# A change to a kernel

A Trainium2 kernel in Tile for eight cores. Each change is traced through the code before it is run; then its result is given, and at the end why.

## The inputs

From the reference program:

~~~python
D_MODEL = 1024
BATCH = 1
SEQ = 1024
DEPTH = 1
GRID_W = 64
CTX_LEN = 256
MLSTM_HEADS = 8
MLSTM_DH = 128
MLSTM_W = MLSTM_HEADS * MLSTM_DH
MLSTM_CHUNK = 64
GLA_HEADS = 4
GLA_DK_HEAD = 128
GLA_DV_HEAD = 256
GLA_DK = GLA_HEADS * GLA_DK_HEAD
GLA_DV = GLA_HEADS * GLA_DV_HEAD
GLA_RANK = 16
GLA_TAU = 16.0
GLA_CHUNK = 16
D_FF = 2816
ALPHA = (2.0 * DEPTH) ** 0.25
BETA = (8.0 * DEPTH) ** -0.25
EPS = 1e-5
SPLITS = (MLSTM_W, MLSTM_W, MLSTM_W, MLSTM_W, 4 * MLSTM_HEADS, GLA_DK, GLA_DK, GLA_DV, GLA_DV, 2 * GLA_RANK, D_MODEL, D_MODEL)
N_IN = sum(SPLITS)
kernel_name = 'hybrid_mlstm_gla_convglu_prefix'
_first_inputs = setup_float32
_narrow_inputs = setup_float32
~~~

The reference program's inputs, by name, type and shape, before any split over the cores:

~~~text
x: bfloat16 [1, 1024, 1024]
c: bfloat16 [1, 1024]
ctx: bfloat16 [1, 256, 1024]
c_ctx: bfloat16 [1024]
w_mod: bfloat16 [1, 1024, 6144]
b_mod: bfloat16 [1, 6144]
w_in: bfloat16 [1, 1024, 9280]
b_in: bfloat16 [1, 9280]
conv_qk: bfloat16 [1, 3, 2048]
gla_gate_w_fwd: bfloat16 [1, 16, 512]
gla_gate_b_fwd: bfloat16 [1, 512]
gla_gate_w_bwd: bfloat16 [1, 16, 512]
gla_gate_b_bwd: bfloat16 [1, 512]
mlstm_norm_g: bfloat16 [1, 1024]
gla_norm_g: bfloat16 [1, 1024]
w_branch_mlstm: bfloat16 [1, 1024, 1024]
w_branch_gla: bfloat16 [1, 1024, 1024]
w_out: bfloat16 [1, 1024, 1024]
ln1_g: bfloat16 [1, 1024]
ln1_b: bfloat16 [1, 1024]
w_up: bfloat16 [1, 1024, 5632]
b_up: bfloat16 [1, 5632]
ffn_conv_w: bfloat16 [1, 3, 3, 2816]
ffn_conv_b: bfloat16 [1, 2816]
w_down: bfloat16 [1, 2816, 1024]
b_down: bfloat16 [1, 1024]
ln2_g: bfloat16 [1, 1024]
ln2_b: bfloat16 [1, 1024]
~~~

## The kernel

This version passes the check below. Parts that the changes do not touch are left out, as marked.

~~~python
import numpy as np
import ml_dtypes
import concourse.bass as bass
from concourse import mybir
from concourse.libnrt import PhysicalAddress, get_dma_mask_from_physical, logical_to_physical_core_id
BF = mybir.dt.bfloat16
F32 = mybir.dt.float32
U8 = mybir.dt.uint8
U16 = mybir.dt.uint16
AF = mybir.ActivationFunctionType
OP = mybir.AluOpType
ALL = [list(range(8))]
ALPHA = 2.0 ** 0.25
EPS = 1e-5
BFNP = ml_dtypes.bfloat16
def input_shard_spec():
    return {}
def _tables():
    eye = np.eye(128, dtype=np.float32)
    rev = eye[::-1].copy()
    s = np.arange(128)[:, None]
    t = np.arange(128)[None, :]
# ... lines 23 to 48 left out
def kernel(tc, ins, outs):
# ... lines 50 to 54 left out
    V, S, G, T, D = nc.vector, nc.scalar, nc.gpsimd, nc.tensor, nc.sync
# ... lines 56 to 62 left out
    dm_d = nc.inline_tensor(dm_np, name="t_dm")
    why = "the index is below 8"
    def lim(v, hi):
        return nc.s_assert_within(v, 0, hi, skip_runtime_bounds_check_because=why)
    pid = D.partition_id()
    dr = D.snap(pid & 1)
# ... lines 69 to 72 left out
    vpid = V.partition_id()
    vdr = V.snap(vpid & 1)
    spid = S.partition_id()
    sdr = S.snap(spid & 1)
    NEUTRAL = (AF.Copy, AF.Identity, AF.Square, AF.Abs)
    ep = {"pre": None, "cur": []}
    nosync = mybir.DependencyInfo(mybir.DependencyClass.NoSync, mybir.DependencyReason.DATA)
    def after(a, b):
        tc.add_manual_dep(a.ins, b.ins.name, nosync, reason="order")
    def epoch(name):
        p = S.preload_act_table_set(name)
        for i in ep["cur"]:
            after(p, i)
        if ep["pre"] is not None:
            after(p, ep["pre"])
        ep["pre"], ep["cur"] = p, []
    def act(out, in_, func, **kw):
        i = S.activation(out=out, in_=in_, func=func, **kw)
        if func not in NEUTRAL:
            after(i, ep["pre"])
            ep["cur"].append(i)
        return i
    from contextlib import ExitStack
    with ExitStack() as es:
        keep = es.enter_context(tc.sbuf_pool(name="keep", bufs=1))
        pp = es.enter_context(tc.psum_pool(name="pp", bufs=1))
        cnt = [0]
        BUFS = {"A": 3, "M": 3, "B": 2}
        stream = ["any"]
        def bank(shape, dt=F32):
            cnt[0] += 1
            t = stream[0] if stream[0] != "any" else "AMBAMBAM"[cnt[0] % 8]
            return pp.tile(shape, dt, tag=t, bufs=BUFS[t], name=f"bank{cnt[0]}")
        def tl(pool, shape, dt, name, **kw):
            return pool.tile(shape, dt, name=name, **kw)
        ph1 = ExitStack()
        p1 = ph1.enter_context(tc.sbuf_pool(name="p1", bufs=1))
        def x2(shape, name, dt=BF):
            return tl(p1, shape, dt, name, tag="xc", bufs=11)
        def w4(shape, name, dt=F32):
            return tl(p1, shape, dt, name, tag="w4", bufs=2)
        def w2(shape, name):
            return tl(p1, shape, BF, name, tag="w2", bufs=6)
        def scr(shape, name):
            return tl(p1, shape, F32, name, tag="scr", bufs=1)
        def chunked(src, n0, n):
            return src[:, n0:n0 + n].rearrange("(k p) n -> p k n", p=128) if isinstance(n0, int) else src[:, bass.ds(n0, n)].rearrange("(k p) n -> p k n", p=128)
        epoch("exp_and_others")
        crows = tl(keep, [16, 128], BF, "crows")
        D.dma_start(out=crows[0:8, :], in_=ins["c"][0, :].rearrange("(k p) -> k p", p=128))
        D.dma_start(out=crows[8:16, :], in_=ins["c_ctx"][:].rearrange("(k p) -> k p", p=128))
# ... lines 124 to 126 left out
        D.dma_start(out=bmr[:], in_=ins["b_mod"][0, :].rearrange("(g h p) -> g h p", h=8, p=128)[:, bass.ds(pid, 1), :].rearrange("g h p -> g (h p)"))
# ... lines 128 to 131 left out
        D.dma_start(out=cb[:, 0:2, :].rearrange("p a f -> p (a f)"), in_=cb_d[:, 0:256])
        ident, jrev = cb[:, 0, :], cb[:, 1, :]
        rmat = tl(keep, [128, 128], BF, "rmat")
        D.dma_start(out=rmat[:], in_=r2_d[bass.ds(dr, 1), :, :].rearrange("a p f -> (a p) f"))
        NV = 420
# ... lines 137 to 140 left out
        D.dma_start(out=wv[:, :, 0:256], in_=chunked(w_in[0], hh * 256 + 5152, 256))
        D.dma_start(out=wv[:, :, 256:384], in_=chunked(w_in[0], pid * 128 + 2048, 128))
        D.dma_start(out=wg32[:], in_=chunked(w_in[0], 4096, 32))
        D.dma_start(out=wv[:, :, 388:420], in_=chunked(w_in[0], 7200, 32))
        for t, o, n, st in ((bg32, 0, 32, 4096), (bv, 0, 256, hh * 256 + 5152), (bv, 256, 128, pid * 128 + 2048), (bv, 388, 32, 7200)):
# ... lines 146 to 157 left out
        D.dma_start(out=gw[0:16, :], in_=ins["gla_gate_w_fwd"][0, :, bass.ds(hh * 128, 128)])
        D.dma_start(out=gw[16:32, :], in_=ins["gla_gate_w_bwd"][0, :, bass.ds(hh * 128, 128)])
        D.dma_start(out=gw[32:33, :], in_=ins["gla_gate_b_fwd"][0:1, bass.ds(hh * 128, 128)])
        D.dma_start(out=gw[33:34, :], in_=ins["gla_gate_b_bwd"][0:1, bass.ds(hh * 128, 128)])
        dmask = tl(p1, [34, 2], F32, "dmask")
        D.dma_start(out=dmask[:], in_=dm_d[bass.ds(dr, 1), :, :].rearrange("a p f -> (a p) f"))
        cf = tl(p1, [128, 3, 128], F32, "cf")
        D.dma_start(out=cf[:].rearrange("p a f -> p (a f)"), in_=cf_d[:, :])
        wqg, wkg = w2([128, 8, 128], "wqg"), w2([128, 8, 128], "wkg")
        for j, wt in ((1, wkg), (0, wqg)):
            D.dma_start(out=wt[:], in_=chunked(w_in[0], hh * 128 + 4128 + 512 * j, 128))
        wq, wk = w2([128, 8, 128], "wq"), w2([128, 8, 128], "wk")
        for j, wt in ((1, wk), (0, wq)):
            D.dma_start(out=wt[:], in_=chunked(w_in[0], pid * 128 + 1024 * j, 128))
        xown = tl(keep, [128, 1024], BF, "xown")
        D.dma_start(out=xown[:], in_=ins["x"][0, bass.ds(pid * 128, 128), :])
# ... lines 174 to 177 left out
        wo = x2([128, 8, 128], "wo")
        def wfull(src, name):
            r = []
            for hf in range(2):
                w = tl(keep, [128, 8, 512], BF, f"{name}{hf}", tag="wst", bufs=5)
                D.dma_start(out=w[:], in_=src[:, hf * 512:(hf + 1) * 512].rearrange("(k p) n -> p k n", p=128))
                r.append(w)
            return r
        D.dma_start(out=wo[:], in_=chunked(w_in[0], pid * 128 + 3072, 128))
# ... lines 187 to 190 left out
        V.scalar_tensor_tensor(out=cs[:, 1, :], in0=cs[:, 0, :], scalar=1.0, in1=crows[:], op0=OP.add, op1=OP.mult)
        csb = tl(keep, [16, 128], BF, "csb")
        V.tensor_scalar(out=csb[:], in0=cs[:, 1, :], scalar1=0.5, scalar2=None, op0=OP.mult)
        ps = bank([128, 2, 8])
        T.matmul(ps[:].rearrange("p a b -> p (a b)"), lhsT=csb[:], rhs=cb[0:16, 0, 0:16], start=True, stop=True)
        sc_t = tl(keep, [128, 2, 8], BF, "sc_t")
        V.tensor_copy(out=sc_t[:], in_=ps[:])
        V.tensor_copy(out=scb[:], in_=sc_t[:, 0, :].rearrange("p (k a) -> p k a", a=1).to_broadcast([128, 8, 128]))
        col = tl(keep, [128, 16], F32, "col")
        ps = bank([128, 6])
        T.matmul(ps[:], lhsT=bmr[:], rhs=cb[0:6, 0, 0:6], start=True, stop=True)
        V.tensor_copy(out=col[:, 0:6], in_=ps[:])
        ps = bank([128, 2, 2])
# ... lines 204 to 207 left out
        V.tensor_scalar(out=mod_my[:, 0, :], in0=ps[:, 0, :], scalar1=col[:, 0:1], scalar2=None, op0=OP.add)
        V.tensor_scalar(out=mod_my[:, 1, :], in0=ps[:, 1, :], scalar1=col[:, 1:2], scalar2=1.0, op0=OP.add, op1=OP.add)
        mod1 = tl(p1, [128, 8, 4], F32, "mod1")
        with tc.collective(replica_groups=ALL, shared_outs=[mod1[:]], sems=1) as cc:
            inc = cc.remote_dma_broadcast_einops(mod1[:], mod_my[:].rearrange("p a b -> p (a b)"), remote_sem=cc.sems[0], repeat="R p f -> S p R f")
            cc.wait_inc(cc.sems[0], inc, acquire=[mod1[:]])
            trig = [i for i in nc.cur_bb.bb.instructions if i.engine == mybir.EngineType.Pool][-1]
        rowf = tl(keep, [12, 384], BF, "rowf")
# ... lines 216 to 243 left out
        gmod = tl(keep, [128, 8, 260], BF, "gmod")
        recv_g = tl(keep, [128, 8, 256], BF, "recv_g")
        recv_m = tl(keep, [128, 8, 128], BF, "recv_m")
        cx = ExitStack()
        cc = cx.enter_context(tc.collective(replica_groups=ALL, shared_outs=[pv[:], pkq[:], gmod[:], recv_g[:], recv_m[:]], sems=4))
# ... lines 249 to 252 left out
        ut = tl(keep, [128, 8, 1280], BF, "ut", tag="ut")
        def transpose8(src, ident_):
            r = []
            for hf in range(2):
                ps = bank([128, 4, 128])
                for i in range(4):
                    k = hf * 4 + i
                    T.matmul(ps[:, i, :], lhsT=src[:, k * 128:(k + 1) * 128], rhs=ident_, start=True, stop=True)
                r.append(ps)
            return r
        AFF = {1: (0, 256, 1), 5: (256, 512, 0), 9: (768, 512, 0)}
# ... lines 264 to 279 left out
        vm = tl(p1, [128, 10, 130], BF, "vm")
        graw = tl(p1, [128, 10, 36], F32, "graw")
        rb = tl(p1, [128, 10, 32], BF, "rb")
        G.memset(vm[:, :, 128:130], 1.0)
        def v_chunk(c):
            o = 0 if c < 6 else 256
            ps = bank([128, NV])
            for k in range(8):
                T.matmul(ps[:, o:NV], lhsT=ut[:, k, c * 128:(c + 1) * 128], rhs=wv[:, k, o:NV], start=(k == 0), stop=(k == 7))
            V.tensor_tensor(out=graw[:, c, :], in0=ps[:, 384:420], in1=bv[:, 384:420], op=OP.add)
            V.tensor_tensor(out=vm[:, c, 0:128], in0=ps[:, 256:384], in1=bv[:, 256:384], op=OP.add)
            if c < 6:
                V.tensor_tensor(out=vg[:, c, :], in0=ps[:, 0:256], in1=bv[:, 0:256], op=OP.add)
        for c in range(6):
            v_chunk(c)
        ps = bank([128, 10])
        T.matmul(ps[:], lhsT=rowa[:], rhs=cb[0:16, 0, 6:16], start=True, stop=True)
        V.tensor_copy(out=col[:, 6:16], in_=ps[:])
        stream[0] = "B"
        qg = tl(p1, [128, 1024], BF, "qg", tag="qg")
        kg = tl(p1, [128, 1280], BF, "kg")
        for wt, dst, j, rng in ((wkg, kg, 1, ((0, 256, 0), (256, 512, 256))), (wqg, qg, 0, ((256, 512, 0),))):
# ... lines 302 to 306 left out
        for arm in tc.SwitchCoreId([mybir.EngineType.Pool], n=128):
# ... lines 308 to 311 left out
            for dst, src in ((pv[:], vg[:, 2:6, :]), (pkq[:, 0, :], kg[:, 256:768]), (pkq[:, 1, :], qg[:, 0:512])):
                cc.remote_dma(dst, src, remote_sem=cc.sems[3], pid=pa.pnc, routing_id=pa.rid, dma_engine_mask=mask)
            cc.wait_inc(cc.sems[3], 3 * get_dma_mask_from_physical(to, mine).bit_count(), acquire=[pv[:], pkq[:]])
        stream[0] = "any"
        for c in range(6, 10):
# ... lines 317 to 320 left out
        G.tensor_copy(out=kg[:, 768:1280], in_=pkq[:, 0, ::-1])
        G.tensor_copy(out=qg[:, 512:1024], in_=pkq[:, 1, ::-1])
        stream[0] = "A"
# ... lines 324 to 326 left out
        V.tensor_scalar(out=gws[:], in0=gw[:], scalar1=dmask[:, 0:1], scalar2=None, op0=OP.mult)
# ... lines 328 to 341 left out
        stream[0] = "M"
# ... lines 343 to 355 left out
        P = 64
# ... lines 357 to 362 left out
        V.tensor_tensor_scan(out=fl[:], data0=ones[0:P, :], data1=lf[:], initial=0.0, op0=OP.mult, op1=OP.subtract)
        al = tl(p1, [P, 128], F32, "al")
        V.tensor_tensor(out=al[:], in0=gps[0][0:P, :], in1=fl[:], op=OP.subtract)
        cm = tl(p1, [P, 128], F32, "cm")
        V.tensor_tensor_scan(out=cm[:], data0=ones[0:P, :], data1=al[:], initial=-1e30, op0=OP.mult, op1=OP.max)
        ps = bank([128, 1])
        T.matmul(ps[0:P, :], lhsT=ltri[0:P, 0:P], rhs=fl[:, 127:128], start=True, stop=True)
        pcol = tl(p1, [P, 4], F32, "pcol")
        V.tensor_copy(out=pcol[:, 0:1], in_=ps[0:P, :])
        V.tensor_tensor(out=pcol[:, 1:2], in0=cm[:, 127:128], in1=pcol[:, 0:1], op=OP.subtract)
        ps = bank([1, 64])
# ... lines 374 to 377 left out
        V.tensor_tensor_scan(out=mr[:, 0, :], data0=mr[:, 3, :], data1=ps[:], initial=-1e30, op0=OP.add, op1=OP.max)
        V.tensor_scalar(out=mr[:, 0, :], in0=mr[:, 0, :], scalar1=0.0, scalar2=None, op0=OP.max)
        V.tensor_copy(out=mr[:, 1, 1:10], in_=mr[:, 0, 0:9])
        V.tensor_copy(out=mr[:, 1, 33:42], in_=mr[:, 0, 32:41])
        V.tensor_tensor(out=mr[:, 2, :], in0=mr[:, 0, :], in1=mr[:, 1, :], op=OP.subtract)
        ps = bank([128, 2])
        T.matmul(ps[0:P, 0:1], lhsT=mr[:, 1, :], rhs=ones[0:1, 0:1], start=True, stop=True)
        T.matmul(ps[0:P, 1:2], lhsT=mr[:, 2, :], rhs=ones[0:1, 0:1], start=True, stop=True)
        V.tensor_copy(out=pcol[:, 2:4], in_=ps[0:P, 0:2])
        bcol = tl(p1, [P, 1], F32, "bcol")
        V.tensor_tensor(out=bcol[:], in0=pcol[:, 0:1], in1=pcol[:, 2:3], op=OP.add)
        ps = bank([128, 64])
# ... lines 390 to 394 left out
        kw = tl(p1, [P, 128], F32, "kw")
# ... lines 396 to 401 left out
        V.tensor_scalar(out=kw[:], in0=ap_[:], scalar1=pcol[:, 3:4], scalar2=None, op0=OP.subtract)
        ps = bank([128, 3, 64])
# ... lines 404 to 413 left out
        V.tensor_copy(out=dhl[0:P, :], in_=dd[:])
        V.tensor_tensor(out=dlo[:], in0=dd[:], in1=dhl[0:P, :], op=OP.subtract)
        V.tensor_copy(out=dhl[64:128, :], in_=dlo[:])
        ahl = tl(p1, [128, 128], BF, "ahl")
        V.tensor_scalar(out=ahl[0:P, :], in0=ap_[:], scalar1=-1.0, scalar2=None, op0=OP.mult)
        V.scalar_tensor_tensor(out=dlo[:], in0=ap_[:], scalar=-1.0, in1=ahl[0:P, :], op0=OP.mult, op1=OP.subtract)
        V.tensor_copy(out=ahl[64:128, :], in_=dlo[:])
# ... lines 421 to 467 left out
        kst = w2([128, 10, 128], "kst")
        def ks_transpose(cs):
            ps = bank([128, 4, 128])
            n = len(cs)
            for i, c in enumerate(cs):
                T.matmul(ps[:, i, :], lhsT=ks[:, c, :], rhs=ident, start=True, stop=True)
            act(kst[:, cs[0]:cs[0] + n, :], ps[:, 0:n, :], AF.Copy)
        def gstate(c):
            ps = bank([128, 256])
            T.matmul(ps[:], lhsT=kst[:, c, :], rhs=vg[:, c, :], start=True, stop=True)
            if c == 0:
                V.tensor_copy(out=sgf[:], in_=ps[:])
            else:
                V.scalar_tensor_tensor(out=sgf[:], in0=sgf[:], scalar=gdec[:, c:c + 1], in1=ps[:], op0=OP.mult, op1=OP.add)
            if c == 0:
                return None
            sb = tl(p1, [128, 256], BF, "sgb", bufs=3)
            G.tensor_copy(out=sb[:], in_=sgf[:])
            return sb
# ... lines 487 to 489 left out
        for grp in range(2):
# ... lines 491 to 535 left out
            for i in range(4):
# ... lines 537 to 545 left out
                if c < 9:
                    sb = gstate(c)
        cc.wait_inc(cc.sems[0], cinc[0], acquire=[gmod[:]])
        cinc.append(cc.remote_dma_broadcast_einops(recv_g[:], stage_g[:], remote_sem=cc.sems[1], rearrange="R p S f -> S p R f"))
        stream[0] = "M"
# ... lines 551 to 625 left out
        side, late = [], {}
        def sides():
            for i in range(3):
                wt = (w_z, w_ga, late.get("gb"))[i]
# ... lines 630 to 656 left out
        gen = sides()
        def fill(n):
            for _ in range(n):
                next(gen, None)
        orders = [list(range(10)), [1, 0] + list(range(9, 1, -1))]
        sfs = [tl(p1, [128, 129], F32, f"sf{d}") for d in range(2)]
        for idx in range(9):
            for d in range(2):
# ... lines 665 to 671 left out
                if idx >= 1:
                    sb = sball[:, d * 8 + idx - 1, :]
                    G.tensor_copy(out=sb[:, 0:129], in_=sf[:])
                    states[d][orders[d][idx + 1]] = sb
            fill(1)
        qs_ = []
        for d in range(2):
            q = x2([128, 1024], f"qs{d}")
            for hf in range(2):
                sl = slice(hf * 512, hf * 512 + 512)
                G.tensor_tensor(out=q[:, sl], in0=qt[:, sl], in1=wbs[d][:, sl], op=OP.mult)
            qs_.append(q)
        pts = [x2([128, 8, 128], f"pt{d}") for d in range(2)]
        for hf in range(2):
            ps = bank([128, 4, 128])
            for i in range(4):
                j = hf * 4 + i
                T.matmul(ps[:, i, :], lhsT=kt[:, 256 + j * 128:384 + j * 128], rhs=qt[:, j * 128:(j + 1) * 128], start=True, stop=True)
            for d in range(2):
                V.tensor_tensor(out=pts[d][:, hf * 4:hf * 4 + 4, :], in0=ps[:], in1=es_[d][:, hf * 4:hf * 4 + 4, :], op=OP.mult)
        cc.wait_inc(cc.sems[1], cinc[1], acquire=[recv_g[:]])
        stage_m = tl(p1, [128, 8, 128], BF, "stage_m", tag="qg")
        hs = w4([128, 8, 128], "hs")
        mv = tl(p1, [128, 8, 2], F32, "mv")
        mh = tl(p1, [128, 8], F32, "mh")
        V.memset(mh[:], -0.5)
        rs = tl(p1, [128, 2, 8], F32, "rs")
        xg = x2([128, 1024], "xg")
        def gla_norm():
            was, stream[0] = stream[0], "A"
            mh1 = late["mh1"] = tl(keep, [128, 4], F32, "mh1")
            V.memset(mh1[:], -0.5)
            gsum = []
            for hf in range(2):
                ps = bank([128, 2, 256])
                T.matmul(ps[:], lhsT=ident, rhs=recv_g[:, 4 * hf:4 * hf + 4:2, :], start=True, stop=False)
                T.matmul(ps[:], lhsT=jrev, rhs=recv_g[:, 4 * hf + 1:4 * hf + 4:2, :], start=False, stop=True)
                gsum.append(ps)
            ss = tl(keep, [128, 4], F32, "ss")
            sq = tl(keep, [128, 256], BF, "sq")
            for h in range(4):
                act(sq[:], gsum[h // 2][:, h % 2, :], AF.Square, accum_out=ss[:, h:h + 1])
            V.tensor_scalar(out=ss[:], in0=ss[:], scalar1=1.0 / 256.0, scalar2=EPS, op0=OP.mult, op1=OP.add)
            G.tensor_tensor(out=ss[:], in0=ss[:], in1=mh1[:], op=OP.pow)
            for h in range(4):
                o = xg[:, h * 256:(h + 1) * 256]
                if h % 2:
                    V.tensor_scalar(out=o, in0=gsum[h // 2][:, h % 2, :], scalar1=ss[:, h:h + 1], scalar2=None, op0=OP.mult)
                else:
                    act(o, gsum[h // 2][:, h % 2, :], AF.Copy, scale=ss[:, h:h + 1])
            stream[0] = was
        gla_norm()
        stream[0] = "A"
        gzt = side[0]
        xgt = x2([128, 8, 128], "xgt")
        for hf, ps in enumerate(transpose8(xg, ident)):
            V.tensor_tensor(out=xgt[:, hf * 4:hf * 4 + 4, :], in0=ps[:], in1=gzt[:, hf * 4:hf * 4 + 4, :], op=OP.mult)
        stream[0] = "M"
        for hf in range(2):
            for j in range(hf * 4, hf * 4 + 4):
                c = 2 + j
                ps = bank([128, 2, 256])
                for d in range(2):
                    T.matmul(ps[:, d, 0:129], lhsT=pts[d][:, j, :], rhs=vm[:, c, 0:129], start=True, stop=False)
                    T.matmul(ps[:, d, 0:129], lhsT=qs_[d][:, j * 128:(j + 1) * 128], rhs=states[d][c][:, 0:129], start=False, stop=True)
                rd = tl(p1, [128, 2], F32, "rd", bufs=3)
                act(rd[:], ps[:, :, 128], AF.Abs)
                V.tensor_tensor(out=rd[:], in0=rd[:], in1=em2[:, j, :], op=OP.max)
                V.reciprocal(out=rd[:], in_=rd[:])
                th = tl(p1, [128, 128], F32, "th", bufs=2)
                act(th[:], ps[:, 0, 0:128], AF.Copy, scale=rd[:, 0:1])
                V.scalar_tensor_tensor(out=hs[:, j, :], in0=ps[:, 1, 0:128], scalar=rd[:, 1:2], in1=th[:], op0=OP.mult, op1=OP.add)
                st = tl(p1, [128, 6], F32, "bst", bufs=3)
                V.bn_stats(out=st[:], in_=hs[:, j, :])
                V.bn_aggr(out=mv[:, j, :], in_=st[:])
                fill(1)
            r4s = rs[:, 0, hf * 4:hf * 4 + 4]
            V.tensor_scalar(out=r4s, in0=mv[:, hf * 4:hf * 4 + 4, 1], scalar1=EPS, scalar2=None, op0=OP.add)
            G.tensor_tensor(out=r4s, in0=r4s, in1=mh[:, 0:4], op=OP.pow)
            V.scalar_tensor_tensor(out=rs[:, 1, hf * 4:hf * 4 + 4], in0=mv[:, hf * 4:hf * 4 + 4, 0], scalar=-1.0, in1=r4s, op0=OP.mult, op1=OP.mult)
        for j in range(8):
            t1 = tl(p1, [128, 128], BF, "hn", bufs=2)
            if j in (5, 7):
                V.tensor_scalar(out=t1[:], in0=hs[:, j, :], scalar1=rs[:, 0, j:j + 1], scalar2=rs[:, 1, j:j + 1], op0=OP.mult, op1=OP.add)
            else:
                act(t1[:], hs[:, j, :], AF.Identity, scale=rs[:, 0, j:j + 1], bias=rs[:, 1, j:j + 1])
            ps = bank([128, 128])
            T.matmul(ps[:], lhsT=t1[:], rhs=ident, start=True, stop=True)
            last_m = V.tensor_tensor(out=stage_m[:, bass.ds(slots[j], 1), :].rearrange("p a f -> p (a f)"), in0=ps[:], in1=ogt[:, j * 128:(j + 1) * 128], op=OP.mult)
            fill(1)
        cinc.append(cc.remote_dma_broadcast_einops(recv_m[:], stage_m[:], remote_sem=cc.sems[2], rearrange="R p S f -> S p R f"))
        fill(99)
        gzt, tga, tgb = side
        w_bg, w_bm = late["bg"], late["bm"]
        cc.wait_inc(cc.sems[2], cinc[2], acquire=[recv_m[:]])
        cx.close()
        gmc2 = tl(keep, [128, 8, 2], F32, "gmc2")
        V.tensor_tensor(out=gmc2[:], in0=gmod[:, :, 256:258], in1=gmod[:, :, 258:260], op=OP.add)
        us = tl(keep, [128, 8], F32, "us")
        ub = tl(keep, [128, 8], F32, "ub")
        V.tensor_tensor(out=us[:], in0=colb[:, 34:42], in1=gmc2[:, :, 1], op=OP.mult)
        V.tensor_tensor(out=ub[:], in0=colb[:, 42:50], in1=gmc2[:, :, 1], op=OP.mult)
        V.tensor_tensor(out=ub[:], in0=ub[:], in1=gmc2[:, :, 0], op=OP.add)
        w_o2 = []
        for hf in range(2):
            w = tl(p1, [128, 8, 512], BF, "w_o20", tag="w8") if hf == 0 else tl(keep, [128, 8, 512], BF, "w_o21", tag="wst", bufs=5)
            D.dma_start(out=w[:], in_=ins["w_out"][0, :, hf * 512:hf * 512 + 512].rearrange("(k p) n -> p k n", p=128))
            w_o2.append(w)
            for k in range(0, 8, 2):
                w4d = w[:, k:k + 2, :].rearrange("p k (a f) -> p k a f", f=128)
                i = V.tensor_tensor(out=w4d, in0=w4d, in1=gmod[:, hf * 4:hf * 4 + 4, 0:128].rearrange("p (o a) f -> p o a f", o=1).to_broadcast([128, 2, 4, 128]), op=OP.mult)
                after(i, last_m)
        stream[0] = "A"
        mh1 = late["mh1"]
        mixg = x2([128, 8, 128], "mixg")
        mixt = x2([128, 8, 128], "mixt")
        def wproj(wt, hf, rhs):
            ps = bank([128, 4, 128])
            for b in range(4):
                for k in range(8):
                    T.matmul(ps[:, b, :], lhsT=wt[hf][:, k, b * 128:(b + 1) * 128], rhs=rhs(k), start=(k == 0), stop=(k == 7))
            return ps
        for hf in range(2):
            ps = wproj(w_bg, hf, lambda k: xgt[:, k, :])
            hs_ = slice(hf * 4, hf * 4 + 4)
            V.scalar_tensor_tensor(out=mixg[:, hs_, :], in0=tgb[:, hs_, :], scalar=1.0, in1=ps[:], op0=OP.add, op1=OP.mult)
        for hf in range(2):
            ps = wproj(w_bm, hf, lambda k: recv_m[:, k, ::-1] if k % 2 else recv_m[:, k, :])
            hs_ = slice(hf * 4, hf * 4 + 4)
            t1 = tl(p1, [128, 4, 128], BF, "mth", tag="oth", bufs=2)
            V.scalar_tensor_tensor(out=t1[:], in0=tga[:, hs_, :], scalar=1.0, in1=ps[:], op0=OP.add, op1=OP.mult)
            V.tensor_tensor(out=mixt[:, hs_, :], in0=t1[:], in1=mixg[:, hs_, :], op=OP.add)
        stream[0] = "any"
        UP = ((0, 32), (32, 32), (64, 64))
        u2a = tl(keep, [128, 2, 8, 256], BF, "u2a", tag="wst", bufs=5)
        u2b = tl(keep, [128, 8, 512], BF, "u2b", tag="wst", bufs=5)
        u2 = [u2a[:, 0, :, :], u2a[:, 1, :, :], u2b[:]]
        cx = ExitStack()
        cu = cx.enter_context(tc.collective(replica_groups=ALL, shared_outs=u2, sems=3))
        incs = []
        lst1 = tl(keep, [128, 2, 6], F32, "lst1")
        mv1 = tl(keep, [128, 4], F32, "mv1")
        pso = [bank([128, 512]) for hf in range(2)]
        for hf in range(2):
            T.matmul(pso[hf][:], lhsT=ident, rhs=xown[:, hf * 512:hf * 512 + 512], start=True, stop=False)
        for k0 in range(0, 8, 4):
            for hf in range(2):
                for k in range(k0, k0 + 4):
                    T.matmul(pso[hf][:], lhsT=mixt[:, k, :], rhs=w_o2[hf][:, k, :], start=False, stop=(k == 7))
        for hf in range(2):
            V.bn_stats(out=lst1[:, hf, :], in_=pso[hf][:])
        V.bn_aggr(out=mv1[:, 0:2], in_=lst1[:].rearrange("p a f -> p (a f)"))
        V.tensor_scalar(out=mv1[:, 2:3], in0=mv1[:, 1:2], scalar1=EPS / ALPHA ** 2, scalar2=None, op0=OP.add)
        G.tensor_tensor(out=mv1[:, 3:4], in0=mv1[:, 2:3], in1=mh1[:, 0:1], op=OP.pow)
        V.scalar_tensor_tensor(out=mv1[:, 2:3], in0=mv1[:, 0:1], scalar=-1.0, in1=mv1[:, 3:4], op0=OP.mult, op1=OP.mult)
        xh1 = tl(keep, [128, 1024], BF, "xh1", tag="uo")
        act(xh1[:, 0:512], pso[0][:], AF.Identity, scale=mv1[:, 3:4], bias=mv1[:, 2:3])
        V.tensor_scalar(out=xh1[:, 512:1024], in0=pso[1][:], scalar1=mv1[:, 3:4], scalar2=mv1[:, 2:3], op0=OP.mult, op1=OP.add)
        u2mt = tl(keep, [128, 2, 8, 64], BF, "u2mt", tag="side0")
        u2f = u2mt[:].rearrange("p i k t -> p (i k t)")
        u2m = [u2f[:, 8 * o:8 * o + 8 * n].rearrange("p (k t) -> p k t", k=8) for o, n in UP]
        xps = transpose8(xh1, ident)
        for i, (t0, n) in enumerate(UP):
            for k in range(8):
                o = u2m[i][:, k, :]
                src = xps[k // 4][:, k % 4, t0:t0 + n]
                if k >= 4:
                    ep["cur"].append(act(o, src, AF.Identity, scale=us[:, k:k + 1], bias=ub[:, k:k + 1]))
                else:
                    last_u = V.tensor_scalar(out=o, in0=src, scalar1=us[:, k:k + 1], scalar2=ub[:, k:k + 1], op0=OP.mult, op1=OP.add)
            incs.append(cu.remote_dma_broadcast_einops(u2[i], u2m[i].rearrange("p k t -> p (k t)"), remote_sem=cu.sems[i], repeat="R p f -> S p R f"))
        for _ in range(11):
            ps = bank([128, 512])
            T.matmul(ps[:], lhsT=ident, rhs=xh1[:, 512:1024], start=True, stop=True)
        for i in range(3):
            cu.wait_inc(cu.sems[i], incs[i], acquire=[u2[i]])
        cx.close()
        epoch("gelu_apprx_tanh_and_others")
        wfn = tl(keep, [128, 8 * 704 + 3072], BF, "wfn", tag="ut")
        wup = wfn[:, 0:5632].rearrange("p (k i n) -> p k i n", k=8, i=2)
        wdn = wfn[:, 5632:8704].rearrange("p (a n) -> p a n", a=3)
        for i in range(2):
            D.dma_start(out=wup[:, :, i, :], in_=chunked(ins["w_up"][0], pid * 352 + 2816 * i, 352))
        D.dma_start(out=wdn[:, 0:2, :], in_=ins["w_down"][0, bass.ds(pid * 352, 256), :].rearrange("(a p) n -> p a n", p=128))
        D.dma_start(out=wdn[0:96, 2, :], in_=ins["w_down"][0, bass.ds(pid * 352 + 256, 96), :])
        lnr = tl(keep, [128, 4, 1024], BF, "lnr", tag="wst", bufs=5)
        for i, n in enumerate(("ln1_g", "ln1_b", "ln2_g", "ln2_b")):
            D.dma_start(out=lnr[:, i, :], in_=ins[n][0:1, :].to_broadcast([128, 1024]))
        MT = (128, 128, 96)
        colf = tl(keep, [128, 3, 12], F32, "colf")
# ... lines 862 to 871 left out
        ph1.close()
        p2 = es.enter_context(tc.sbuf_pool(name="p2", bufs=1, reuse_waits="tile"))
        bdn = tl(p2, [128, 1024], BF, "bdn")
        G.dma_start(out=bdn[:], in_=ins["b_down"][0:1, :].to_broadcast([128, 1024]))
# ... lines 876 to 889 left out
        EARLY = ((3, 4, 5), (0, 1, 2, 6, 7, 8))
        LATE = (((), ()), ((0, 1, 2), ()), ((0, 1, 2, 6, 7, 8), (3, 4, 5)))
        accb = [tl(p2, [128, 2, 8, 64], BF, f"accb{m}") for m in range(3)]
        def tapview(m, par, tap):
            dy, dx = tap // 3, tap % 3
            return gpad[m][0:MT[m], par + dy:min(par + dy + 16, 18):2, dx:dx + 64]
        def up(ps, i, gv, m):
            t0, n = UP[i]
            t0 = 0 if i == 2 else t0
            for k in range(8):
                T.matmul(ps[0:MT[m], :, t0:t0 + n], lhsT=wup[:, k, gv, m * 128:m * 128 + MT[m]],
                         rhs=u2[i][:, :, k * n:(k + 1) * n], start=(k == 0), stop=(k == 7))
        accs = {}
        def conv_dve(m, par, taps, first, last):
            n = MT[m]
            if first:
# ... lines 906 to 915 left out
        for i, gv, m in [(i, gv, m) for i in range(2) for gv in range(2) for m in range(3)]:
# ... lines 917 to 935 left out
            if gv == 0:
                for par in range(2):
                    taps = (EARLY if i == 0 else LATE[m])[par]
                    if taps and i == 1 and m == 2 and par == 1:
                        acc = accs[m, par][0:n, :, :]
                        for tap in taps:
# ... lines 942 to 944 left out
                            o_ = accb[m][0:n, par, :, :] if tap == taps[-1] else acc
                            G.tensor_tensor(out=o_, in0=acc, in1=t1[0:n, :, :], op=OP.add)
                    elif taps:
                        conv_dve(m, par, taps, i == 0, i == 1 or not LATE[m][par])
        actv = [tl(p2, [128, 16, 64], BF, f"actv{m}") for m in range(3)]
        for m in range(3):
            n = MT[m]
            for par in range(2):
                rest = [t for t in range(9) if t not in EARLY[par] + LATE[m][par]]
                ge = tl(p2, [128, 8, 64], BF, "ge", bufs=3)
                src = accb[m][0:n, par, :, :]
                if rest:
                    ps = bank([128, 8, 64])
                    for j, tap in enumerate(rest):
                        T.matmul(ps[0:n, :, :], lhsT=dg[0:n, 9 * m + tap, 0:n], rhs=tapview(m, par, tap), start=(j == 0), stop=False)
                    T.matmul(ps[0:n, :, :], lhsT=ident[0:n, 0:n], rhs=src, start=False, stop=True)
                    src = ps[0:n, :, :]
                act(ge[0:n, :, :], src, AF.Gelu_apprx_tanh, bias=colf[0:n, m, 9:10])
                V.tensor_tensor(out=actv[m][0:n, par:16:2, :], in0=ge[0:n, :, :], in1=val[m][0:n, par:16:2, :], op=OP.mult)
        hb = tl(p2, [128, 1024], F32, "hb")
        t1 = tl(p2, [128, 1024], F32, "hbt")
        for hf in range(2):
            sl = slice(hf * 512, hf * 512 + 512)
            V.tensor_tensor(out=t1[:, sl], in0=xh1[:, sl], in1=lnr[:, 0, sl], op=OP.mult)
        V.tensor_tensor(out=t1[:], in0=t1[:], in1=lnr[:, 1, :], op=OP.add)
        V.tensor_tensor(out=hb[:].rearrange("p (a f) -> p a f", f=128), in0=g2v, in1=bdn[:].rearrange("p (a f) -> p a f", f=128), op=OP.mult)
        V.scalar_tensor_tensor(out=hb[:], in0=t1[:], scalar=ALPHA, in1=hb[:], op0=OP.mult, op1=OP.add)
        st = tl(p2, [128, 3, 6], F32, "lst")
        h2 = tl(p2, [128, 1024], F32, "h2")
        PC = ((0, 512), (512, 256), (768, 256))
        part = [tl(p2, [128, 8, n], BF, f"part{i}") for i, (o, n) in enumerate(PC)]
        for pi, (o, w) in enumerate(PC):
            for r in range(8):
# ... lines 978 to 983 left out
                else:
                    act(part[pi][:, r, :], ps[:], AF.Copy)
            incs.append(ct.remote_dma_broadcast_einops(rcv[pi][:], part[pi][:], remote_sem=ct.sems[pi], rearrange="R p S f -> S p R f"))
        for pi, (o, w) in enumerate(PC):
            ct.wait_inc(ct.sems[pi], incs[pi], acquire=[rcv[pi][:]])
            ps = bank([128, w])
            for r in range(8):
# ... lines 991 to 1005 left out
        for arm in tc.SwitchCoreId([mybir.EngineType.Pool], n=128):
# ... lines 1007 to 1013 left out
            if rank == 0:
                total = sum(get_dma_mask_from_physical(p, to[0]).bit_count() for p in to)
                for q in range(2):
                    ct.wait_inc(ct.sems[3 + q], total, acquire=[every[q][:]])
        for q in range(2):
            D.dma_start(out=out[0, :, q * 512:(q + 1) * 512].rearrange("(r p) f -> p r f", p=128), in_=every[q][:])
        cx.close()
~~~

## The check

Each version is built for the chip and then run in the instruction-level simulator with its race detector on. The run must end, and the outputs must be finite and agree with the reference within bounds. A version can fail by a data race, a semaphore race, a deadlock, NaN or inf, wrong values, a read of memory that it has not written, or a refusal by the build. The simulator fills memory that was never written with NaN and refuses most reads of bytes that still belong to an earlier tile. Tile gives a tile its slot at its first write; tiles of one tag take their slots in the order in which the code first writes them, while other ready work may be reordered; a deadlock over slots is found when the kernel is built.

## Change 1, to the kernel above

~~~diff
--- before.py
+++ after.py
@@ -79,6 +79,28 @@
     nosync = mybir.DependencyInfo(mybir.DependencyClass.NoSync, mybir.DependencyReason.DATA)
     def after(a, b):
         tc.add_manual_dep(a.ins, b.ins.name, nosync, reason="order")
+    class InOrder:
+        engines = []
+        def __init__(self, eng):
+            self.eng, self.on, self.last = eng, False, None
+            InOrder.engines.append(self)
+        def __getattr__(self, name):
+            f = getattr(self.eng, name)
+            if name not in ("matmul", "activation", "tensor_tensor", "tensor_scalar", "scalar_tensor_tensor", "tensor_copy", "reciprocal", "bn_stats", "bn_aggr"):
+                return f
+            def call(*args, **kw):
+                i = f(*args, **kw)
+                if self.on:
+                    if self.last is not None:
+                        after(i, self.last)
+                    self.last = i
+                return i
+            return call
+    def in_order(on):
+        for e in InOrder.engines:
+            e.on, e.last = on, None
+    InOrder.engines = []
+    V, S, G, T = InOrder(nc.vector), InOrder(nc.scalar), InOrder(nc.gpsimd), InOrder(nc.tensor)
     def epoch(name):
         p = S.preload_act_table_set(name)
         for i in ep["cur"]:
@@ -695,76 +717,147 @@
         mv = tl(p1, [128, 8, 2], F32, "mv")
         mh = tl(p1, [128, 8], F32, "mh")
         V.memset(mh[:], -0.5)
+        mh1 = tl(keep, [128, 4], F32, "mh1")
+        V.memset(mh1[:], -0.5)
         rs = tl(p1, [128, 2, 8], F32, "rs")
         xg = x2([128, 1024], "xg")
-        def gla_norm():
-            was, stream[0] = stream[0], "A"
-            mh1 = late["mh1"] = tl(keep, [128, 4], F32, "mh1")
-            V.memset(mh1[:], -0.5)
-            gsum = []
+        xgt = x2([128, 8, 128], "xgt")
+        hps, ths = {}, {}
+        def main_a(j0):
+            stream[0] = "M"
+            for j in (j0, j0 + 1):
+                c = 2 + j
+                stream[0] = "A" if j in (3, 7) else "M"
+                ps = hps[j] = bank([128, 2, 256])
+                for d in range(2):
+                    T.matmul(ps[:, d, 0:129], lhsT=pts[d][:, j, :], rhs=vm[:, c, 0:129], start=True, stop=False)
+                    T.matmul(ps[:, d, 0:129], lhsT=qs_[d][:, j * 128:(j + 1) * 128], rhs=states[d][c][:, 0:129], start=False, stop=True)
+            rd = ths[j0] = tl(p1, [128, 2, 2], F32, "rd", bufs=3)
+            for j in (j0, j0 + 1):
+                act(rd[:, j - j0, :], hps[j][:, :, 128], AF.Abs)
+            V.tensor_tensor(out=rd[:], in0=rd[:], in1=em2[:, j0:j0 + 2, :], op=OP.max)
+            V.reciprocal(out=rd[:], in_=rd[:])
+        def main_b(j0):
+            rd = ths[j0]
+            for j in (j0, j0 + 1):
+                th = tl(p1, [128, 128], F32, "th", bufs=2)
+                act(th[:], hps[j][:, 0, 0:128], AF.Copy, scale=rd[:, j - j0, 0:1])
+                V.scalar_tensor_tensor(out=hs[:, j, :], in0=hps[j][:, 1, 0:128], scalar=rd[:, j - j0, 1:2], in1=th[:], op0=OP.mult, op1=OP.add)
+                st = tl(p1, [128, 6], F32, "bst", bufs=3)
+                V.bn_stats(out=st[:], in_=hs[:, j, :])
+                V.bn_aggr(out=mv[:, j, :], in_=st[:])
+        def rstd(hf):
+            r4s = rs[:, 0, hf * 4:hf * 4 + 4]
+            V.tensor_scalar(out=r4s, in0=mv[:, hf * 4:hf * 4 + 4, 1], scalar1=EPS, scalar2=None, op0=OP.add)
+            G.tensor_tensor(out=r4s, in0=r4s, in1=mh[:, 0:4], op=OP.pow)
+        def shift(hf):
+            V.scalar_tensor_tensor(out=rs[:, 1, hf * 4:hf * 4 + 4], in0=mv[:, hf * 4:hf * 4 + 4, 0], scalar=-1.0, in1=rs[:, 0, hf * 4:hf * 4 + 4], op0=OP.mult, op1=OP.mult)
+        hns = {}
+        def norm(j, on_v):
+            t1 = hns[j] = tl(p1, [128, 128], BF, "hn", bufs=4)
+            if on_v:
+                V.tensor_scalar(out=t1[:], in0=hs[:, j, :], scalar1=rs[:, 0, j:j + 1], scalar2=rs[:, 1, j:j + 1], op0=OP.mult, op1=OP.add)
+            else:
+                act(t1[:], hs[:, j, :], AF.Identity, scale=rs[:, 0, j:j + 1], bias=rs[:, 1, j:j + 1])
+        def stage(j):
+            stream[0] = "M"
+            ps = bank([128, 128])
+            T.matmul(ps[:], lhsT=hns[j][:], rhs=ident, start=True, stop=True)
+            return V.tensor_tensor(out=stage_m[:, bass.ds(slots[j], 1), :].rearrange("p a f -> p (a f)"), in0=ps[:], in1=ogt[:, j * 128:(j + 1) * 128], op=OP.mult)
+        gsum = []
+        def gla_sum():
+            stream[0] = "A"
             for hf in range(2):
                 ps = bank([128, 2, 256])
                 T.matmul(ps[:], lhsT=ident, rhs=recv_g[:, 4 * hf:4 * hf + 4:2, :], start=True, stop=False)
                 T.matmul(ps[:], lhsT=jrev, rhs=recv_g[:, 4 * hf + 1:4 * hf + 4:2, :], start=False, stop=True)
                 gsum.append(ps)
-            ss = tl(keep, [128, 4], F32, "ss")
-            sq = tl(keep, [128, 256], BF, "sq")
-            for h in range(4):
-                act(sq[:], gsum[h // 2][:, h % 2, :], AF.Square, accum_out=ss[:, h:h + 1])
+        ss = tl(keep, [128, 4], F32, "ss")
+        sq = tl(keep, [128, 256], BF, "sq")
+        def gla_square(h):
+            act(sq[:], gsum[h // 2][:, h % 2, :], AF.Square, accum_out=ss[:, h:h + 1])
+        def gla_rstd():
             V.tensor_scalar(out=ss[:], in0=ss[:], scalar1=1.0 / 256.0, scalar2=EPS, op0=OP.mult, op1=OP.add)
             G.tensor_tensor(out=ss[:], in0=ss[:], in1=mh1[:], op=OP.pow)
-            for h in range(4):
-                o = xg[:, h * 256:(h + 1) * 256]
-                if h % 2:
-                    V.tensor_scalar(out=o, in0=gsum[h // 2][:, h % 2, :], scalar1=ss[:, h:h + 1], scalar2=None, op0=OP.mult)
-                else:
-                    act(o, gsum[h // 2][:, h % 2, :], AF.Copy, scale=ss[:, h:h + 1])
-            stream[0] = was
-        gla_norm()
+        def gla_scale(h):
+            o = xg[:, h * 256:(h + 1) * 256]
+            if h % 2:
+                V.tensor_scalar(out=o, in0=gsum[h // 2][:, h % 2, :], scalar1=ss[:, h:h + 1], scalar2=None, op0=OP.mult)
+            else:
+                act(o, gsum[h // 2][:, h % 2, :], AF.Copy, scale=ss[:, h:h + 1])
+        in_order(True)
+        main_a(0)
+        fill(1)
+        main_a(2)
+        main_b(0)
+        fill(1)
+        main_a(4)
+        main_b(2)
+        rstd(0)
+        fill(1)
+        main_a(6)
+        main_b(4)
+        shift(0)
+        gla_sum()
+        main_b(6)
+        rstd(1)
+        norm(0, False)
+        norm(1, False)
+        last_m = stage(0)
+        norm(2, False)
+        stage(1)
+        norm(3, False)
+        stage(2)
+        stage(3)
+        gla_square(0)
+        gla_square(1)
+        shift(1)
+        fill(1)
+        norm(5, True)
+        norm(4, False)
+        stage(5)
+        norm(6, False)
+        norm(7, True)
+        stage(4)
+        stage(7)
+        last_m = stage(6)
+        cinc.append(cc.remote_dma_broadcast_einops(recv_m[:], stage_m[:], remote_sem=cc.sems[2], rearrange="R p S f -> S p R f"))
+        gla_square(2)
+        gla_square(3)
+        gla_rstd()
+        fill(2)
+        for h in range(4):
+            gla_scale(h)
+        fill(1)
         stream[0] = "A"
-        gzt = side[0]
-        xgt = x2([128, 8, 128], "xgt")
         for hf, ps in enumerate(transpose8(xg, ident)):
-            V.tensor_tensor(out=xgt[:, hf * 4:hf * 4 + 4, :], in0=ps[:], in1=gzt[:, hf * 4:hf * 4 + 4, :], op=OP.mult)
-        stream[0] = "M"
-        for hf in range(2):
-            for j in range(hf * 4, hf * 4 + 4):
-                c = 2 + j
-                ps = bank([128, 2, 256])
-                for d in range(2):
-                    T.matmul(ps[:, d, 0:129], lhsT=pts[d][:, j, :], rhs=vm[:, c, 0:129], start=True, stop=False)
-                    T.matmul(ps[:, d, 0:129], lhsT=qs_[d][:, j * 128:(j + 1) * 128], rhs=states[d][c][:, 0:129], start=False, stop=True)
-                rd = tl(p1, [128, 2], F32, "rd", bufs=3)
-                act(rd[:], ps[:, :, 128], AF.Abs)
-                V.tensor_tensor(out=rd[:], in0=rd[:], in1=em2[:, j, :], op=OP.max)
-                V.reciprocal(out=rd[:], in_=rd[:])
-                th = tl(p1, [128, 128], F32, "th", bufs=2)
-                act(th[:], ps[:, 0, 0:128], AF.Copy, scale=rd[:, 0:1])
-                V.scalar_tensor_tensor(out=hs[:, j, :], in0=ps[:, 1, 0:128], scalar=rd[:, 1:2], in1=th[:], op0=OP.mult, op1=OP.add)
-                st = tl(p1, [128, 6], F32, "bst", bufs=3)
-                V.bn_stats(out=st[:], in_=hs[:, j, :])
-                V.bn_aggr(out=mv[:, j, :], in_=st[:])
-                fill(1)
-            r4s = rs[:, 0, hf * 4:hf * 4 + 4]
-            V.tensor_scalar(out=r4s, in0=mv[:, hf * 4:hf * 4 + 4, 1], scalar1=EPS, scalar2=None, op0=OP.add)
-            G.tensor_tensor(out=r4s, in0=r4s, in1=mh[:, 0:4], op=OP.pow)
-            V.scalar_tensor_tensor(out=rs[:, 1, hf * 4:hf * 4 + 4], in0=mv[:, hf * 4:hf * 4 + 4, 0], scalar=-1.0, in1=r4s, op0=OP.mult, op1=OP.mult)
-        for j in range(8):
-            t1 = tl(p1, [128, 128], BF, "hn", bufs=2)
-            if j in (5, 7):
-                V.tensor_scalar(out=t1[:], in0=hs[:, j, :], scalar1=rs[:, 0, j:j + 1], scalar2=rs[:, 1, j:j + 1], op0=OP.mult, op1=OP.add)
-            else:
-                act(t1[:], hs[:, j, :], AF.Identity, scale=rs[:, 0, j:j + 1], bias=rs[:, 1, j:j + 1])
-            ps = bank([128, 128])
-            T.matmul(ps[:], lhsT=t1[:], rhs=ident, start=True, stop=True)
-            last_m = V.tensor_tensor(out=stage_m[:, bass.ds(slots[j], 1), :].rearrange("p a f -> p (a f)"), in0=ps[:], in1=ogt[:, j * 128:(j + 1) * 128], op=OP.mult)
-            fill(1)
-        cinc.append(cc.remote_dma_broadcast_einops(recv_m[:], stage_m[:], remote_sem=cc.sems[2], rearrange="R p S f -> S p R f"))
+            V.tensor_tensor(out=xgt[:, hf * 4:hf * 4 + 4, :], in0=ps[:], in1=side[0][:, hf * 4:hf * 4 + 4, :], op=OP.mult)
         fill(99)
         gzt, tga, tgb = side
         w_bg, w_bm = late["bg"], late["bm"]
-        cc.wait_inc(cc.sems[2], cinc[2], acquire=[recv_m[:]])
-        cx.close()
+        mixg = x2([128, 8, 128], "mixg")
+        mixt = x2([128, 8, 128], "mixt")
+        w_o2 = []
+        for hf in range(2):
+            w = tl(p1, [128, 8, 512], BF, "w_o20", tag="w8") if hf == 0 else tl(keep, [128, 8, 512], BF, "w_o21", tag="wst", bufs=5)
+            D.dma_start(out=w[:], in_=ins["w_out"][0, :, hf * 512:hf * 512 + 512].rearrange("(k p) n -> p k n", p=128))
+            w_o2.append(w)
+        def prescale(hf):
+            for k in range(0, 8, 2):
+                w4d = w_o2[hf][:, k:k + 2, :].rearrange("p k (a f) -> p k a f", f=128)
+                V.tensor_tensor(out=w4d, in0=w4d, in1=gmod[:, hf * 4:hf * 4 + 4, 0:128].rearrange("p (o a) f -> p o a f", o=1).to_broadcast([128, 2, 4, 128]), op=OP.mult)
+        def wproj(wt, hf, rhs):
+            ps = bank([128, 4, 128])
+            for b in range(4):
+                for k in range(8):
+                    T.matmul(ps[:, b, :], lhsT=wt[hf][:, k, b * 128:(b + 1) * 128], rhs=rhs(k), start=(k == 0), stop=(k == 7))
+            return ps
+        stream[0] = "A"
+        prescale(0)
+        for hf in range(2):
+            ps = wproj(w_bg, hf, lambda k: xgt[:, k, :])
+            hs_ = slice(hf * 4, hf * 4 + 4)
+            V.scalar_tensor_tensor(out=mixg[:, hs_, :], in0=tgb[:, hs_, :], scalar=1.0, in1=ps[:], op0=OP.add, op1=OP.mult)
         gmc2 = tl(keep, [128, 8, 2], F32, "gmc2")
         V.tensor_tensor(out=gmc2[:], in0=gmod[:, :, 256:258], in1=gmod[:, :, 258:260], op=OP.add)
         us = tl(keep, [128, 8], F32, "us")
@@ -772,29 +865,9 @@
         V.tensor_tensor(out=us[:], in0=colb[:, 34:42], in1=gmc2[:, :, 1], op=OP.mult)
         V.tensor_tensor(out=ub[:], in0=colb[:, 42:50], in1=gmc2[:, :, 1], op=OP.mult)
         V.tensor_tensor(out=ub[:], in0=ub[:], in1=gmc2[:, :, 0], op=OP.add)
-        w_o2 = []
-        for hf in range(2):
-            w = tl(p1, [128, 8, 512], BF, "w_o20", tag="w8") if hf == 0 else tl(keep, [128, 8, 512], BF, "w_o21", tag="wst", bufs=5)
-            D.dma_start(out=w[:], in_=ins["w_out"][0, :, hf * 512:hf * 512 + 512].rearrange("(k p) n -> p k n", p=128))
-            w_o2.append(w)
-            for k in range(0, 8, 2):
-                w4d = w[:, k:k + 2, :].rearrange("p k (a f) -> p k a f", f=128)
-                i = V.tensor_tensor(out=w4d, in0=w4d, in1=gmod[:, hf * 4:hf * 4 + 4, 0:128].rearrange("p (o a) f -> p o a f", o=1).to_broadcast([128, 2, 4, 128]), op=OP.mult)
-                after(i, last_m)
-        stream[0] = "A"
-        mh1 = late["mh1"]
-        mixg = x2([128, 8, 128], "mixg")
-        mixt = x2([128, 8, 128], "mixt")
-        def wproj(wt, hf, rhs):
-            ps = bank([128, 4, 128])
-            for b in range(4):
-                for k in range(8):
-                    T.matmul(ps[:, b, :], lhsT=wt[hf][:, k, b * 128:(b + 1) * 128], rhs=rhs(k), start=(k == 0), stop=(k == 7))
-            return ps
-        for hf in range(2):
-            ps = wproj(w_bg, hf, lambda k: xgt[:, k, :])
-            hs_ = slice(hf * 4, hf * 4 + 4)
-            V.scalar_tensor_tensor(out=mixg[:, hs_, :], in0=tgb[:, hs_, :], scalar=1.0, in1=ps[:], op0=OP.add, op1=OP.mult)
+        prescale(1)
+        cc.wait_inc(cc.sems[2], cinc[2], acquire=[recv_m[:]])
+        cx.close()
         for hf in range(2):
             ps = wproj(w_bm, hf, lambda k: recv_m[:, k, ::-1] if k % 2 else recv_m[:, k, :])
             hs_ = slice(hf * 4, hf * 4 + 4)
@@ -840,6 +913,7 @@
                 else:
                     last_u = V.tensor_scalar(out=o, in0=src, scalar1=us[:, k:k + 1], scalar2=ub[:, k:k + 1], op0=OP.mult, op1=OP.add)
             incs.append(cu.remote_dma_broadcast_einops(u2[i], u2m[i].rearrange("p k t -> p (k t)"), remote_sem=cu.sems[i], repeat="R p f -> S p R f"))
+        in_order(False)
         for _ in range(11):
             ps = bank([128, 512])
             T.matmul(ps[:], lhsT=ident, rhs=xh1[:, 512:1024], start=True, stop=True)
@@ -965,7 +1039,8 @@
         t1 = tl(p2, [128, 1024], F32, "hbt")
         for hf in range(2):
             sl = slice(hf * 512, hf * 512 + 512)
-            V.tensor_tensor(out=t1[:, sl], in0=xh1[:, sl], in1=lnr[:, 0, sl], op=OP.mult)
+            i = V.tensor_tensor(out=t1[:, sl], in0=xh1[:, sl], in1=lnr[:, 0, sl], op=OP.mult)
+            after(i, last_u)
         V.tensor_tensor(out=t1[:], in0=t1[:], in1=lnr[:, 1, :], op=OP.add)
         V.tensor_tensor(out=hb[:].rearrange("p (a f) -> p a f", f=128), in0=g2v, in1=bdn[:].rearrange("p (a f) -> p a f", f=128), op=OP.mult)
         V.scalar_tensor_tensor(out=hb[:], in0=t1[:], scalar=ALPHA, in1=hb[:], op0=OP.mult, op1=OP.add)
~~~

### Trace

1. The diff, hunk by hunk.
 - Hunk 1 adds `InOrder`, a wrapper that chains listed instructions per engine with `after`, and rebinds `V, S, G, T`.
 - Hunk 2 moves `mh1` out of `gla_norm` and splits the rest of it into `gla_*`; splits the main loop into `main_a`, `main_b`, `rstd`, `shift`, `norm` and `stage`; changes `rd` to [128,2,2] and `hn` to 4 buffers; moves banks 3 and 7 to tag "A"; reorders the `fill` calls; and hoists the `w_o2` loads, `mixg`, and `wproj` of `w_bg` above the wait on `cc.sems[2]`.
 - Hunk 3 deletes the old places of those blocks, including `after(i, last_m)`.
 - Hunk 4 adds `in_order(False)`.
 - Hunk 5 adds `after(i, last_u)`.

2. Does the wrapper break any caller? `__getattr__` runs only for names missing on the wrapper. `eng`, `on` and `last` are set in `__init__`, so it does not recurse. `memset`, `preload_act_table_set`, `dma_start` and `tensor_tensor_scan` pass through unchanged. `act` uses `i.ins`, and `call` returns the original `i`. `engines` is emptied before the four are built, and `in_order` reaches all four. `vpid` and `spid` are taken earlier, from the bare engines. Closures such as `transpose8` see the new binding.

3. Can the chains alone form a cycle? Each edge points from an instruction to an earlier one in code order. Data dependencies also point backwards. Only a slot wait can point forwards, so it is enough that every tag touched has its release written before the reuse.

4. PSUM tag "M" has 3 slots. `main_a(0)` takes two, for j=0 and j=1. `main_a(2)` takes the third for j=2, and j=3 goes to "A". `main_b(0)` comes next and holds the last reads of `hps[0]` and `hps[1]`. `main_a(4)` then writes j=4 and j=5 into those slots. On VectorE the reads of `main_b(0)` follow the `rd` operations of `main_a(2)`, which need only matmuls j=2 and j=3; TensorE issues those before j=4. There is no cycle.
 `main_b(2)` frees j=2 and j=3. `main_a(6)` puts j=6 in "M" and j=7 in "A". `main_b(4)` and `main_b(6)` free the rest before `stage(0)`. Each `stage` takes one "M" bank, and its own VectorE multiply releases it. Three successive stages fit, and the fourth waits on the first's multiply, already written.

5. PSUM tag "A" has 3 slots. At `gla_sum`, j=3 was released by `main_b(2)`. The live set is j=7 and two `gsum` banks, exactly three. `main_b(6)` frees j=7. `transpose8(xg, ident)` needs two banks: one is j=7's old slot, and the other is freed by `gla_scale(0)` and `gla_scale(1)`, all written before it. The following `wproj` banks are released by the `scalar_tensor_tensor` of the same pass. This closes.

6. What do the interleaved `fill` calls take? The body of `sides` is partly left out, so its bank tag is not visible. Their instructions join the chains in the order emitted. If a fill held an "M" bank across a yield, j=2 could be starved; no printed line shows that, and "B" has no other user from `main_a(0)` to `wproj`. This point remains unseen.

7. SBUF rotations. `hn` has 4 slots: norms 0, 1, 2, 3, then 5, 4, 6, 7. Norm 5 reuses norm 0's slot, read by `stage(0)`. Norms 4, 6 and 7 reuse those of 1, 2 and 3, read by `stage(1)` to `stage(3)`, all earlier. `rd` has 3 slots and four tiles; the fourth, in `main_a(6)`, needs `main_b(0)` finished, which is earlier. `th` with 2 and `bst` with 3 are each consumed within their own j iteration. `hns[j]` is always written before `stage(j)`: 5 before `stage(5)`, 4 before `stage(4)`, 7 before `stage(7)`, 6 before `stage(6)`.

8. Tag "xc". The first-write order on printed lines is `qs0, qs1, pt0, pt1, xg, xgt, mixg, mixt`, as before. Creating `xgt` earlier does not take the slot; its first write does, after `xg` is written. Whatever `xg` displaces is a tile older than it. The main loop writes no "xc" tile.

9. Values of the split. `rd[:, j - j0, :]` takes `hps[j][:, :, 128]`, two values, one per d. `em2[:, j0:j0 + 2, :]` matches [128,2,2]. `main_b` uses `rd[:, j - j0, 0:1]` and `1:2`, the old scalars. `rstd(0)` runs after `main_b(2)`, so `mv[:, 0:4, 1]` is complete. `shift(0)` precedes `norm(0)`. `rstd(1)` follows `main_b(6)`, and `shift(1)` precedes norms 5, 4, 6 and 7. All eight `stage` calls precede the broadcast of `stage_m`. Each h is squared before `gla_rstd`, and `ss` is scaled before `gla_scale`. The power stays on GpSimd with SBUF operands, so PSUM is not touched there.

10. Accumulation bits. In each `hps` bank the d=0 pair finishes before the d=1 `start=True`. The Trainium skill's PSUM page says `first_mm` clears bits over the whole bank and keeps data, so the finished half survives. The chain fixes that order on TensorE.

11. Who writes the moved reads? `recv_g` is acquired on `cc.sems[1]` before this block, and `gmod` on `cc.sems[0]` earlier still. `prescale` and `gmc2` read `gmod` before `cx.close()`, after its own acquire. `side[0]` is read after 16 fills, against 9 before. `late["bg"]` is taken after `fill(99)`. `recv_m` is read only by `wproj(w_bm, ...)`, after its wait. `mh1` is filled by a memset before its first use, and the later `mv1` power uses that name. `late["mh1"]` has no printed reader left.

12. Weight tiles. `w_o20` (tag "w8") and `w_o21` (tag "wst") are loaded after `fill(99)`. Could `w_o21` wait on a `w_bm` half whose reads come later? Even then TensorE could run both `wproj(w_bm)` passes into separate "A" banks without the VectorE steps behind `prescale(1)`. `u2a`, `u2b` still come after in "wst".

13. Across cores: the send of `recv_m` needs only stages, and its wait follows it on each core. `gla_rstd` on GpSimd is independent of the arrival.

14. Does ordering replace synchronisation? The chain adds NoSync edges also between VectorE pairs with a true dependency, such as the `rd` maximum and its `reciprocal`. The skill's VectorE page says a same-engine read after write needs a semaphore. Tile's tracking records the data dependency from tile access separately; no line shows the manual edge removing it. The removed `after(i, last_m)` was NoSync, so no wait goes with it.

15. The tail. `cnt` advances by the same number of printed banks, so the "any" rotation is unchanged. `pso` and `xps` are four consecutive entries of "AMBAMBAM", at most two of any tag. `in_order(False)` comes before the eleven filler matmuls. `last_u` is set for k<4, long before its new use. Growth is about 512 bytes for `hn`; the total cannot be formed.

16. Weighing. No printed line gives a fault. The riskiest change is the total per-engine order against three "A" slots at `gla_sum`, closed by `main_b(2)` preceding it. What remains is the unseen `sides` and the overlapping NoSync edges. The forecast is that the version should pass.

Verdict before the run: it passes the check (chance of passing: 75 in 100).

### Result

The version passed the check.

## Why change 1 passed

A near version deadlocked:

~~~text
concourse.bass_interp.DeadlockException: Deadlock detected!
Tile w_bg1_2271 (needed by I-2272, InstDMACopy from kernel.py::205) is waiting for a slot of tag 'wst' of pool 'keep' (bufs=5); all of that tag's slots are held by w_bg0_2269, w_ga0_189, w_ga1_191, w_gb0_1974, w_gb1_1976.
Tile bank156_2061 (needed by I-2062, InstMatmult from kernel.py::92) is waiting for a slot of tag 'M' of pool 'pp' (bufs=3); all of that tag's slots are held by bank153_2032, bank154_2037, bank155_2056.
If the tiles on a line above must be live at the same time, raise bufs= for their tag or give some of them another tag.
[cut]
~~~

From that version to this one:

~~~diff
--- before.py
+++ after.py
@@ -728,4 +728,5 @@
             for j in (j0, j0 + 1):
                 c = 2 + j
+                stream[0] = "A" if j in (3, 7) else "M"
                 ps = hps[j] = bank([128, 2, 256])
                 for d in range(2):
@@ -754,5 +755,5 @@
         hns = {}
         def norm(j, on_v):
-            t1 = hns[j] = tl(p1, [128, 128], BF, "hn", bufs=2)
+            t1 = hns[j] = tl(p1, [128, 128], BF, "hn", bufs=4)
             if on_v:
                 V.tensor_scalar(out=t1[:], in0=hs[:, j, :], scalar1=rs[:, 0, j:j + 1], scalar2=rs[:, 1, j:j + 1], op0=OP.mult, op1=OP.add)
~~~

The tightest place is the fourth bank, j=3. `main_a(2)` writes j=2 and j=3 before `main_b(0)` has released j=0 and j=1, while tag "M" has 3 slots. `stream[0] = "A" if j in (3, 7) else "M"` puts j=3 in an "A" slot.

Without that line, j=0, 1 and 2 fill "M". The first matmul of j=3 waits for j=0's slot, whose last readers are in `main_b(0)`. On VectorE the chain places those after `main_a(2)`'s `V.tensor_tensor(out=rd[:], ...)`, which needs the Abs of j=3, and so j=3's matmuls. On ScalarE, `main_b(0)`'s copies likewise sit behind that Abs. This is a cycle.

The near version's message fits: `bank156_2061` waits on "M", held by `bank153_2032`, `bank154_2037` and `bank155_2056`. The four banks are consecutive, and within each pair the numbers are five apart, as one tile and the four matmuls of one j in `main_a` would be. That is j=3 against j=0, 1 and 2. The other line that differs, `hn` from 2 buffers to 4, concerns a tag that the printed lines of the message do not name. Its other line, `w_bg1_2271` on 'wst', likely follows from the same stall: side work stands in the same engine chains (`sides` is partly left out).

The deciding rule comes from the code and the message: a slot is freed only after its tile's last access, here by its last readers, and `after` fixes where those stand on each engine. In the earlier loop no such chain fixed that order, and in the code each j was read out before the next j's bank was written.

On a chip. No chip run of this version is shown, and a pass in the simulator leaves that open.

The trace in hindsight. Step 4 decided it: "the third for j=2, and j=3 goes to "A"". It tests a cycle only for j=4, however, and does not say that j=3 in "M" would have closed one. Step 16 names `gla_sum` as the riskiest place; the near version's message points to `main_a(2)`.

Step 13 is incomplete. The chains put the matmuls of `stage(0)` behind those of `gla_sum` on TensorE, and `norm(4, False)` behind `gla_square(0)` and `gla_square(1)` on ScalarE, so the send of `recv_m` also stands behind the arrival of `recv_g`. That closes no cycle, because `recv_g` is sent before this block on every core. Recounted: 9 + 7 = 16 fills before `side[0]` is read; 24 printed banks from the start of the rewritten stretch through the last `wproj`, before and after (8 for the j loop, 2 for `gsum`, 8 for the stages, 2 for the transpose, 4 for `wproj`); 2 × 256 = 512 bytes per partition for `hn`.

Step 6 and the hypothetical in step 12 rested on left-out lines. The pass settles both for the build: neither the side work nor the weight tiles deadlock here.

To carry over. When instructions are chained per engine and a loop is software-pipelined, count the tiles of each tag written before the first release stage, and check that the releasing instruction does not stand behind one that needs the waiting tile.
